# A change to a kernel

A Trainium2 kernel in raw Bass for eight cores. Each change is traced through the code before it is run; then its result is given, and at the end why.

## The inputs

From the reference program:

~~~python
D_MODEL = 1024
BATCH = 8
SEQ = 2048
DEPTH = 2
N_MIXERS = 2
N_LAYERS_A = (DEPTH + 1) // 2
N_LAYERS_B = DEPTH // 2
D_CONV = D_MODEL
CONV_WIDTH = 31
HEAD_DIM = 64
N_HEADS_B = D_MODEL // HEAD_DIM
D_ATTN = N_HEADS_B * HEAD_DIM
DILATED_GROUPS = ((128, 1), (512, 4), (2048, 16))
N_GROUPS = len(DILATED_GROUPS)
BLOCK = 128
IN_COLS_B = N_GROUPS * 3 * D_ATTN + D_ATTN
NORM_EPS = 1e-6
NEG_INF = -1e30
def setup_inputs(seed: int = 0) -> dict:
    key = jax.random.key(seed)
    ks = jax.random.split(key, 16)
    f32 = jnp.float32
    nrm = lambda k, shape, s: jax.random.normal(k, shape, f32) * s
    return {
        "x": nrm(ks[0], (BATCH, SEQ, D_MODEL), 1.0),
        "c": nrm(ks[1], (BATCH, D_MODEL), 1.0),
        "norm_g": 1.0 + nrm(ks[2], (DEPTH, D_MODEL), 0.05),
        "ada_w": nrm(ks[3], (DEPTH, D_MODEL, 3 * D_MODEL), D_MODEL ** -0.5),
        "ada_b": nrm(ks[4], (DEPTH, 3 * D_MODEL), 0.02),
        "a_w_in": nrm(ks[5], (N_LAYERS_A, D_MODEL, 3 * D_CONV), D_MODEL ** -0.5),
        "a_conv_w": nrm(ks[6], (N_LAYERS_A, CONV_WIDTH, D_CONV), CONV_WIDTH ** -0.5),
        "a_conv_b": nrm(ks[7], (N_LAYERS_A, D_CONV), 0.02),
        "a_ln_g": 1.0 + nrm(ks[8], (N_LAYERS_A, D_CONV), 0.05),
        "a_ln_b": nrm(ks[9], (N_LAYERS_A, D_CONV), 0.02),
        "a_w_out": nrm(ks[10], (N_LAYERS_A, D_CONV, D_MODEL), D_CONV ** -0.5),
        "b_w_in": nrm(ks[11], (N_LAYERS_B, D_MODEL, IN_COLS_B), D_MODEL ** -0.5),
        "b_q_norm": 1.0 + nrm(ks[12], (N_LAYERS_B, N_GROUPS, HEAD_DIM), 0.05),
        "b_k_norm": 1.0 + nrm(ks[13], (N_LAYERS_B, N_GROUPS, HEAD_DIM), 0.05),
        "b_w_out": nrm(ks[14], (N_LAYERS_B, D_ATTN, D_MODEL), D_ATTN ** -0.5),
    }
~~~

## The kernel

This version passes the check below. Parts that the changes do not touch are left out, as marked.

~~~python
import numpy as np
import concourse.bass as bass
import concourse.mybir as mybir
from concourse.bass_utils import run_bass_kernel_spmd
F32 = mybir.dt.float32
BF16 = mybir.dt.bfloat16
AF = mybir.ActivationFunctionType
ALU = mybir.AluOpType
S = 2048
D = 1024
NT = 16
DILS = (1, 4, 16)
EPS = 1e-6
KW = 31
NVEC = 48 + 8 + 8 + 128 + 9
V_NG = (0, 8)
V_SHB = (16, 32)
V_SCB = (24, 40)
V_LNG, V_LNB = 48, 56
V_CONVB = 64
V_QG = 192
V_KG = V_QG + 6
SEMS = (
    "vecs_in", "cT_in", "cst_in", "consts_set", "silu_c", "sc2h", "screp", "gq8",
    "mod_mm", "modT", "modA", "later_mm", "gate",
    "ss", "std", "rstd_x", "xn_pool", "xn_dve", "hT_tr", "hT_raw", "hT_act", "hT_dve",
    "ag_mm", "sig", "u", "taps_pool", "taps_dve", "conv_mm", "c", "c_moved", "csq", "s1_mm", "s2_mm", "s1", "s2",
    "mu", "mu2", "var", "lnvar", "rstd_c", "nmr",
    "z0_mm", "sz0", "cn", "cnm", "sn", "uz", "wo0_in", "out_mm", "og", "x_add",
    "v_ones", "item_mm", "sq", "nrm_mm", "ln_q", "rstd_q", "qk", "vt", "turn_mm", "v",
    "sz1", "s_mm", "pexp", "pmask", "pv_mm", "ln_den", "rden", "onum", "uT", "wo1_in",
)
class Arena:
    def __init__(self, nc, nbytes):
        self.nbytes = nbytes
        self.t = nc.alloc_sbuf_tensor("arena", [128, nbytes // 4], F32)
        self.tb = self.t.bitcast(BF16)
        self.off = 0
        self.limit = nbytes
    def reset(self, off=0):
        self.off = off
    def alloc(self, shape, dtype):
        n = 1
        for s_ in shape:
            n *= s_
        esz = 4 if dtype == F32 else 2
        nb = (n * esz + 31) // 32 * 32
        o = self.off
        self.off += nb
        assert self.off <= self.limit, f"arena overflow {self.off} > {self.limit}"
        if dtype == F32:
            ap = self.t[:, o // 4: o // 4 + n]
        else:
            ap = self.tb[:, o // 2: o // 2 + n]
        if len(shape) == 2:
            return ap.rearrange("p (a b) -> p a b", a=shape[0])
        if len(shape) == 3:
            return ap.rearrange("p (a b c) -> p a b c", a=shape[0], b=shape[1])
        return ap
def rem(q):
    return q // 4 + 4 * (q % 4)
CONV_LAG = 9
READ_AT = {4 * _cc + 5: _cc for _cc in range(8)}
Z_AHEAD, OUT_LAG, TURN_LAG = 6, 9, 22
TAIL = TURN_LAG + 8 * 2 + 5
LAST_TURN = 4
LATER = [(0, 2, j) for j in range(4)] + [(1, part, j) for part in range(3) for j in range(4)]
LATER_Z = {n: k for k, n in enumerate((1, 3, 5, 7, 8, 10, 11, 13, 14, 16, 17, 19))}
LATER_1 = {n: k + 12 for k, n in enumerate((4, 6, 8, 10))}
GATES_BEFORE = [0]
for _l, _part, _j in LATER:
    GATES_BEFORE.append(GATES_BEFORE[-1] + (1 if _part == 2 else 0))
LAG = 13
ITEMS = [(kind, 0, r) for r in range(4) for kind in "qkv"]
# ... lines 75 to 77 left out
NI = len(ITEMS)
def count_before(kinds):
    n = [0]
    for kind, _, _ in ITEMS:
        n.append(n[-1] + (1 if kind in kinds else 0))
    return n
QK_BEFORE, Z_BEFORE = count_before("qk"), count_before("z")
TURN0 = 17
V_ORDER = sorted([(TURN0 + k4, 1, 0, k4) for k4 in range(4)]
                 + [(i, 0, g, r) for i, (kind, g, r) in enumerate(ITEMS) if kind == "v" and g > 0])
V_DONE = {(g, b4): n + 1 for n, (_, _, g, b4) in enumerate(V_ORDER)}
WTILES = [(0, "q"), (0, "k"), (0, "v"), (0, "z"), (1, "q"), (1, "k"), (1, "v"), (2, "q"), (2, "k"), (2, "v")]
WT = {t: i for i, t in enumerate(WTILES)}
WT_LAST = [max(i for i, (kind, g, _) in enumerate(ITEMS) if (g, kind) == t) for t in WTILES]
PACKS = []
for _h in range(2):
    for _p in range(8):
        PACKS.append((_h, 0, None, [(kb, 256 if kb < 15 else 128, 256 * (kb % 2)) for kb in (2 * _p, 2 * _p + 1)]))
for _r in range(4):
    for _h in range(2):
# ... lines 98 to 100 left out
NP = len(PACKS)
NP0 = 16
NU = 6 * 4
NREG = 3
STEPS = 8 * NI + LAG + 4
NEARLY = 5
FIRST_OUT = STEPS - 2 * NEARLY + 1
def item_at(t):
    return divmod(t, NI) if 0 <= t < 8 * NI else None
def pack_at(a):
    return divmod(a, NP) if 0 <= a < 8 * NP else None
def build():
    nc = bass.Bass("TRN2", target_bir_lowering=False, dynamic_dma_scratch_size=4096)
    sem = {n: nc.alloc_semaphore(n) for n in SEMS}
    xy_moved = [nc.alloc_semaphore(f"xy_moved{i}") for i in range(NT)]
    gbias_in = [nc.alloc_semaphore(f"gbias_in{i}") for i in range(4)]
    ada_in = [nc.alloc_semaphore(f"ada_in{i}") for i in range(2)]
    later_in = [nc.alloc_semaphore(f"later_in{i}") for i in range(2)]
    w0s_in = [nc.alloc_semaphore(f"w0s_in{i}") for i in range(2)]
    w0z_in = [nc.alloc_semaphore(f"w0z_in{i}") for i in range(8)]
    u_moved = [nc.alloc_semaphore(f"u_moved{i}") for i in range(4)]
    uph_in = [nc.alloc_semaphore(f"uph_in{i}") for i in range(2)]
    c_out = [nc.alloc_semaphore(f"c_out{i}") for i in range(4)]
    taps_in = [nc.alloc_semaphore(f"taps_in{i}") for i in range(2)]
    st_out = nc.alloc_semaphore("st_out")
    st_in = [nc.alloc_semaphore(f"st_in{i}") for i in range(4)]
    em_in = [nc.alloc_semaphore(f"em_in{i}") for i in range(2)]
    w1_in = [nc.alloc_semaphore(f"w1_in{i}") for i in range(len(WTILES))]
    uT_out = [nc.alloc_semaphore(f"uT_out{i}") for i in range(4)]
    uT_in = [nc.alloc_semaphore(f"uT_in{i}") for i in range(7)]
    def dram(name, shape, kind="ExternalInput"):
        return nc.dram_tensor(name, list(shape), F32, kind=kind).ap()
    x_d = dram("x", [S, D])
    cT_d = dram("cT", [128, 8])
    vecs_d = dram("vecs", [128, NVEC])
    gateb_d = dram("gateb", [1, 2 * D])
    adaw_d = dram("ada_w", [24, 128, 2 * D])
    w0_d = dram("w0", [8, 128, 2 * D])
    w0z_d = dram("w0z", [8, 128, D])
    taps_d = dram("taps", [8, 128, 16 * 3 * 16])
    wo0_d = dram("wo0", [D, D])
# ... lines 142 to 146 left out
    uT_d = nc.dram_tensor("uT_keep", [7, 128, S], BF16, kind="Internal").ap()
    u_d = nc.dram_tensor("conv_in", [8, 16, 128, 128], BF16, kind="Internal").ap()
    c_d = nc.dram_tensor("conv_out", [8, 128, 16, 128], BF16, kind="Internal").ap()
    st_d = nc.dram_tensor("conv_stats", [2, S], F32, kind="Internal").ap()
    x_c = x_d.rearrange("(i r) d -> r i d", r=16)
    y_c = y_d.rearrange("(i r) d -> r i d", r=16)
    xs = nc.alloc_sbuf_tensor("xs", [128, NT, D], F32)
    hT = nc.alloc_sbuf_tensor("hT", [128, 8, S], BF16)
    cst = nc.alloc_sbuf_tensor("cstb", [128, 392], BF16)
    ident = cst[:, 0:128]
    bdones = cst[:, 128:256]
    class_sum = cst[:, 256:384]
    pick = cst[:, 384:392]
    ones_f = nc.alloc_sbuf_tensor("ones_f", [128, 128], F32)
    vecs = nc.alloc_sbuf_tensor("vecs_s", [128, NVEC], F32)
    cT = nc.alloc_sbuf_tensor("cTs", [128, 8], F32)
    sc2 = nc.alloc_sbuf_tensor("sc2", [128, 8, 2], F32)
    sc2h_t = nc.alloc_sbuf_tensor("sc2h", [128, 8, 2], BF16)
    modT = nc.alloc_sbuf_tensor("modT", [128, 2, 16], F32)
    modA = nc.alloc_sbuf_tensor("modA", [128, 2, 8], F32)
    gate_rep = nc.alloc_sbuf_tensor("gate_rep", [128, 2, D], F32)
    ss = nc.alloc_sbuf_tensor("ss", [128, NT], F32)
    rs = nc.alloc_sbuf_tensor("rs", [128, NT], F32)
    gq8 = nc.alloc_sbuf_tensor("gq8", [128, 6], F32)
    epsb = nc.alloc_sbuf_tensor("epsb", [128, 1], F32)
    banks = [nc.alloc_psum_tensor(f"bank{i}", [128, 512], F32) for i in range(8)]
    bankb = [b.bitcast(BF16) for b in banks]
    ar = Arena(nc, (nc.sbuf_bytes_remaining - 64) // 32 * 32)
# ... lines 175 to 182 left out
    ar.limit = top
    ar.reset()
    xn0 = [ar.alloc([4, D], BF16) for _ in range(2)]
    sc2h = sc2h_t[:, :, :]
    adaslot = [[ar.alloc([8, 256], BF16) for _ in range(4)] for _ in range(2)]
    ar.reset()
    cTb = ar.alloc([8, S], BF16)
    zsl0 = [ar.alloc([8, 128], BF16) for _ in range(8)]
    mark0 = ar.off
    cph = ar.alloc([16, 128], BF16)
    csq = [ar.alloc([512], BF16) for _ in range(4)]
    wsl = [ar.alloc([8, 256], BF16) for _ in range(2)]
    ub = ar.alloc([16, 128], BF16)
    uph = [ar.alloc([16, 128], BF16) for _ in range(2)]
    taps = [ar.alloc([48, 16], BF16) for _ in range(2)]
    tapm = [ar.alloc([24, 16, 8], BF16) for _ in range(3)]
    sig = [ar.alloc([512], F32) for _ in range(2)]
    ar.reset(mark0)
    xn1 = ar.alloc([4, D], BF16)
    sqx = ar.alloc([D], BF16)
    S1 = ar.alloc([S], F32)
    S2 = ar.alloc([S], F32)
    t1 = ar.alloc([512], F32)
    og0 = ar.alloc([512], F32)
    t2 = [ar.alloc([512], F32) for _ in range(2)]
    st = t2[0].rearrange("p (a i) -> p a i", a=4)
    szt = [ar.alloc([512], BF16) for _ in range(4)]
    wo0s = ar.alloc([8, D], BF16)
    ar.reset()
    q0 = [ar.alloc([S], BF16) for _ in range(2)]
    k0 = ar.alloc([S], BF16)
    VT = ar.alloc([S], BF16)
    sqt = [ar.alloc([512], BF16) for _ in range(2)]
    sdt = [ar.alloc([512], F32) for _ in range(2)]
    qr = {(g, h): ar.alloc([NREG, 512], BF16) for g in (1, 2) for h in range(2)}
    kr = {g: ar.alloc([NREG, 512], BF16) for g in (1, 2)}
    w1sl = w1sl + [ar.alloc([8, 128], BF16) for _ in range(4)]
    assert ar.off <= mark0
    ar.reset(mark0)
    P0 = [ar.alloc([31 * 128], BF16) for _ in range(2)]
    uT = ar.alloc([S], BF16)
    Vt = [ar.alloc([16, 192], BF16) for _ in range(3)]
    Em = [ar.alloc([6, 256], BF16), top_em1]
    w1sl = w1sl + [ar.alloc([8, 128], BF16) for _ in range(2)]
    sz1 = gate_rep[:, 0, :].bitcast(BF16)
    PT_all = ar.alloc([4, 512], BF16)
    PT = [PT_all[:, i, :] for i in range(4)]
# ... lines 230 to 235 left out
    def sp_program(e):
        e.dma_start(out=vecs[:, :], in_=vecs_d).then_inc(sem["vecs_in"], 16)
        e.dma_start(out=cT[:, :], in_=cT_d).then_inc(sem["cT_in"], 16)
        for tt in range(NT):
            e.dma_start(out=xs[:, tt, :], in_=x_c[rem(tt)]).then_inc(xy_moved[tt], 16)
        for n in range(32 + CONV_LAG):
            cc, r = divmod(n, 4)
# ... lines 243 to 247 left out
            if co >= 0:
                e.wait_ge(sem["c"], 4 * co + j + 1)
                e.dma_start(out=c_d[co][:, 4 * j:4 * j + 4, :], in_=cph[:, 4 * j:4 * j + 4, :]).then_inc(c_out[j], 16)
            if n in (16, 18, 20, 22):
                l, half = divmod((n - 16) // 2, 2)
                e.dma_start(out=gate_rep[:, l, half * 512:half * 512 + 512],
                            in_=gateb_d[0:1, l * D + half * 512:l * D + half * 512 + 512].broadcast_to([128, 512])
                            ).then_inc(gbias_in[2 * l + half], 16)
            cb = READ_AT.get(n)
            if cb is not None:
                if cb >= 2:
                    e.wait_ge(sem["conv_mm"], 4 * (cb - 1))
                for k in range(4):
                    e.wait_ge(u_moved[k], 16 * (cb + 1))
                e.dma_start(out=uph[cb % 2][:, :, :], in_=u_d[cb].rearrange("q (a g) i -> (q a) g i", a=8)
                            ).then_inc(uph_in[cb % 2], 16)
        e.wait_ge(sem["rstd_c"], 1)
        e.wait_ge(sem["nmr"], 1)
        for k in range(2):
            e.dma_start(out=st_d[k].rearrange("(q i) -> q i", i=128), in_=st[0:128:8, 2 * k + 1, :]).then_inc(st_out, 16)
        e.wait_ge(st_out, 32)
        for r in range(4):
            for k, S_ in ((0, S2), (1, S1)):
                e.dma_start(out=S_[:, r * 512:(r + 1) * 512],
                            in_=st_d[k:k + 1, r * 512:(r + 1) * 512].broadcast_to([128, 512])).then_inc(st_in[r], 16)
        for hp in range(7):
            for r in range(4):
                e.wait_ge(sem["uT"], 8 * hp + 2 * r + 2)
                e.dma_start(out=uT_d[hp][:, r * 512:(r + 1) * 512], in_=uT[:, r * 512:(r + 1) * 512]).then_inc(uT_out[r], 16)
        e.wait_ge(sem["item_mm"], 8 * NI)
        for r in range(4):
            e.wait_ge(uT_out[r], 112)
        for hp in range(7):
            e.dma_start(out=hT[:, hp, :], in_=uT_d[hp]).then_inc(uT_in[hp], 16)
        for tt in range(NT):
            e.wait_ge(sem["x_add"], 32 + 2 * (tt + 1))
            e.dma_start(out=y_c[rem(tt)], in_=xs[:, tt, :]).then_inc(xy_moved[tt], 16)
        for tt in range(NT):
            e.wait_ge(xy_moved[tt], 32)
    def pe_program(e):
        hold = {b: None for b in range(8)}
        def take(b, s_, n):
            if hold[b] is not None:
                e.wait_ge(*hold[b])
            hold[b] = (sem[s_], n)
        def columns(slot, b, o):
            for blk in range(2):
                for dc in range(8):
                    mm = e.matmul(banks[b][:, o + 2 * blk:o + 2 * blk + 2], lhsT=slot[:, dc, 128 * blk:128 * blk + 128],
                                  rhs=sc2h[:, dc, :], start=(dc == 0), stop=(dc == 7))
            return mm
        def modulation(part):
            e.wait_ge(ada_in[part], 64)
            if part == 0:
                e.wait_ge(sem["sc2h"], 1)
            take(part, "modT", part + 1)
            for j in range(4):
                mm = columns(adaslot[part][j], part, 4 * j)
            mm.then_inc(sem["mod_mm"], 1)
        def later(k, b):
            l, part, j = LATER[k]
            e.wait_ge(later_in[k % 2], 16 * (k // 2 + 1))
            if part < 2:
                take(b, "modT", 2 + k - GATES_BEFORE[k] + 1)
                mm = columns(laterslot[k % 2 + 2 * (k // 12)], b, 0)
            else:
                if k == 0:
                    e.wait_ge(sem["screp"], 8)
                take(b, "gate", GATES_BEFORE[k] + 1)
                for dc in range(8):
                    mm = e.matmul(banks[b][:, 0:256], lhsT=screp[:, dc, :], rhs=laterslot[k % 2 + 2 * (k // 12)][:, dc, :],
# ... lines 319 to 363 left out
        def conv_tile(m):
            cc, j = divmod(m, 4)
            if j == 0:
                e.wait_ge(uph_in[cc % 2], 16 * (cc // 2 + 1))
            if m % 4 == 0:
                e.wait_ge(sem["taps_dve"], 2 * (m // 4 + 1))
            elif m % 4 == 2:
                e.wait_ge(sem["taps_pool"], m // 4 + 1)
            b = 4 + m % 2
            take(b, "c", m + 1)
            for k in range(4):
                g, o = 4 * j + k, 128 * k
                for shift in range(3):
                    mm = e.matmul(banks[b][:, o + shift:o + 128],
                                  lhsT=tapm[m // 2 % 3][:, 3 * (g % 8) + shift, :, :].rearrange("p a c -> p (a c)"),
                                  rhs=uph[cc % 2][:, g, 0:128 - shift], start=(shift == 0), stop=(shift == 2))
            mm.then_inc(sem["conv_mm"], 1)
        def conv_stats(m):
            e.wait_ge(sem["c"], m + 1)
            e.matmul(banks[6][:, :], lhsT=class_sum, rhs=cph[:, 4 * (m % 4):4 * (m % 4) + 4, :],
                     start=(m == 0), stop=(m == 31)).then_inc(sem["s1_mm"], 1)
            e.wait_ge(sem["csq"], m + 1)
            e.matmul(banks[7][:, :], lhsT=class_sum, rhs=csq[m % 4][:, :],
                     start=(m == 0), stop=(m == 31)).then_inc(sem["s2_mm"], 1)
        def z_tile(n):
            t4, cc = divmod(n, 8)
            if t4 == 0:
                e.wait_ge(w0z_in[cc], 16)
            take(n % 4, "sz0", n + 1)
            for dc in range(8):
                mm = e.matmul(banks[n % 4][:, :], lhsT=zsl0[cc][:, dc, :], rhs=hT[:, dc, t4 * 512:(t4 + 1) * 512],
                              start=(dc == 0), stop=(dc == 7))
            mm.then_inc(sem["z0_mm"], 1)
        def out_tile0(n):
            t4, tt = n // 8, n // 2
            if n % 8 == 0:
                e.wait_ge(sem["uz"], 8 * (t4 + 1))
            if n == 0:
                e.wait_ge(sem["wo0_in"], 128)
            pb = 4 + n % 2
            take(pb, "og", n + 1)
            for kc in range(8):
                mm = e.matmul(banks[pb][:, :], lhsT=cTb[:, kc, tt * 128:(tt + 1) * 128],
                              rhs=wo0s[:, kc, (n % 2) * 512:(n % 2 + 1) * 512], start=(kc == 0), stop=(kc == 7))
            mm.then_inc(sem["out_mm"], 1)
        for n in range(32 + CONV_LAG + 1):
            if n == CONV_LAG + 1:
                take(6, "s1", 1)
                take(7, "s2", 1)
            if n < 32:
                ag_tile(n)
            elif n < 36:
                z_tile(n - 32)
            if 0 <= n - CONV_LAG < 32:
                conv_tile(n - CONV_LAG)
            if n - CONV_LAG - 1 >= 0:
                conv_stats(n - CONV_LAG - 1)
        for n in range(4, 8):
            z_tile(n)
        for n in range(TAIL):
            if 0 <= n - OUT_LAG < 32:
                out_tile0(n - OUT_LAG)
            if 8 <= n + Z_AHEAD < 32:
                z_tile(n + Z_AHEAD)
            if n in LATER_Z:
                later(LATER_Z[n], 6 + LATER_Z[n] % 2)
            t4, k = divmod(n - TURN_LAG, 8)
            if 0 <= t4 < 3 and k < 4:
                transposes(1, t4, xn1, (2 * k, 2 * k + 1))
        def norm_sum(t):
            hp, it = divmod(t, NI)
            n = 24 * hp + QK_BEFORE[it]
            e.wait_ge(sem["sq"], n + 1)
            take(4, "ln_q", n + 1)
            e.matmul(banks[4][:, :], lhsT=bdones, rhs=sqt[n % 2][:, :], start=True, stop=True).then_inc(sem["nrm_mm"], 1)
        def has_norm(t):
            at = item_at(t)
            return at is not None and ITEMS[at[1]][0] in "qk"
        def project(t):
            hp, it = divmod(t, NI)
            kind, g, r = ITEMS[it]
            w = w1sl[WT[(g, kind)]]
            if it == 0 or (g, kind) not in [(g_, k_) for k_, g_, _ in ITEMS[:it]]:
                e.wait_ge(w1_in[WT[(g, kind)]], 16 * (hp + 1))
            if hp == 0 and it < 12:
                e.wait_ge(sem["hT_act"], 8 + 4 * (r + 1))
                e.wait_ge(sem["hT_dve"], 24 + 4 * (r + 1))
            b = it % 4
            if kind == "v" and g > 0:
                take(b, "v", 12 * hp + V_DONE[g, r])
                for blk in range(4):
                    first, last, by = (128 * blk, 128 * blk + 128, 1) if g == 1 else (blk, 512, 4)
                    for dc in range(8):
                        mm = e.matmul(banks[b][:, blk * 128:(blk + 1) * 128],
                                      lhsT=hT[:, dc, 512 * r + first:512 * r + last:by], rhs=w[:, dc, :],
                                      start=(dc == 0), stop=(dc == 7))
                    if blk == 2 and has_norm(t - 1):
                        norm_sum(t - 1)
            else:
                if kind == "v":
                    take(b, "vt", 4 * hp + r + 1)
                elif kind == "z":
                    take(b, "sz1", 4 * hp + Z_BEFORE[it] + 1)
                else:
                    take(b, "qk", 24 * hp + QK_BEFORE[it] + 1)
                for dc in range(8):
                    mm = e.matmul(banks[b][:, :], lhsT=w[:, dc, :], rhs=hT[:, dc, r * 512:(r + 1) * 512],
# ... lines 471 to 474 left out
        def turn(hp, k4):
            e.wait_ge(sem["vt"], 4 * hp + 4)
            b = 6 + k4 % 2
            take(b, "v", 12 * hp + V_DONE[0, k4])
            for i in range(4):
                o = (4 * k4 + i) * 128
                mm = e.transpose(out=bankb[b][:, i * 128:(i + 1) * 128], in_=VT[:, o:o + 128], identity=ident)
            mm.then_inc(sem["turn_mm"], 1)
# ... lines 483 to 498 left out
        def values(hp, a):
# ... lines 500 to 514 left out
            for kb, ncol, off in jobs:
                j = kb % 4
                out = bank[:, 128 * j:128 * j + ncol] if g == 1 else bank[:, j:512:4]
                mm = e.matmul(out, lhsT=Vt[g][:, kb, 64 * h:64 * h + 128], rhs=PT[n % 4][:, off:off + ncol],
                              start=False, stop=False, skip_group_check=True)
            mm.then_inc(sem["pv_mm"], 1)
        def out_part(n, heads):
            tt, half = divmod(n, 2)
            for kc in heads:
                src = hT[:, kc, :] if kc < 7 else uT
                mm = e.matmul(banks[n % 8][:, :], lhsT=src[:, 512 * (tt // 4) + tt % 4:512 * (tt // 4 + 1):4],
                              rhs=wo1s[kc][:, half * 512:(half + 1) * 512], start=(kc == 0), stop=(kc == 7))
            return mm
        def out_nearly(n):
            if n == 0:
                for kc in range(7):
                    e.wait_ge(uT_in[kc], 16)
                e.wait_ge(sem["wo1_in"], 128)
            take(n % 8, "og", 32 + n + 1)
            out_part(n, range(7))
        for t in range(STEPS):
# ... lines 536 to 543 left out
            at = pack_at(t - LAG - 2)
            if at and at[1] >= NP0:
                values(*at)
            if item_at(t) and 0 <= t % NI - TURN0 < 4:
                turn(t // NI, t % NI - TURN0)
            k, odd = divmod(t - FIRST_OUT, 2)
            if 0 <= k < NEARLY and not odd:
                out_nearly(k)
        e.wait_ge(sem["uT"], 64)
        for n in range(32):
            if n < NEARLY:
                mm = out_part(n, (7,))
            else:
                take(n % 8, "og", 32 + n + 1)
                mm = out_part(n, range(8))
            mm.then_inc(sem["out_mm"], 1)
    def act_program(e):
        def norm_square(l, tt, xnb):
            if l == 0:
                e.wait_ge(xy_moved[tt], 16)
            else:
                e.wait_ge(sem["x_add"], 2 * (tt + 1))
                if tt > 0:
                    e.wait_ge(sem["ss"], 16 + tt)
            e.activation(out=xnb, in_=xs[:, tt, :], func=AF.Square, accum_out=ss[:, tt:tt + 1]).then_inc(sem["ss"], 1)
        def norm_root(l, tg):
            ni = 4 * l + tg
            e.wait_ge(sem["ss"], 4 * (ni + 1))
            if ni == 0:
                e.wait_ge(sem["consts_set"], 2)
            e.activation(out=ss[:, tg * 4:tg * 4 + 4], in_=ss[:, tg * 4:tg * 4 + 4], func=AF.Sqrt,
                         scale=1.0 / D, bias=epsb[:, 0:1]).then_inc(sem["std"], 1)
        def norm_stats(tg, xnb):
            if tg >= 2:
                e.wait_ge(sem["hT_tr"], 8 * (tg - 1))
            for j in range(4):
                norm_square(0, 4 * tg + j, xnb[:, j, :])
            norm_root(0, tg)
        def hT_evict(tg, c):
            e.wait_ge(sem["hT_tr"], 32 + 8 * tg + c + 1)
            if tg == 0 and c == 0:
                e.wait_ge(sem["modA"], 2)
            e.activation(out=hT[:, c, tg * 512:(tg + 1) * 512], in_=banks[6 + c % 2][:, :], func=AF.Identity,
                         scale=modA[:, 1, c:c + 1], bias=modT[:, 1, c:c + 1]).then_inc(sem["hT_act"], 1)
        e.wait_ge(sem["cT_in"], 16)
        e.activation(out=sc2[:, :, 0], in_=cT[:, :], func=AF.Silu).then_inc(sem["silu_c"], 1)
        e.activation(out=sc2[:, :, 1], in_=cT[:, :], func=AF.Silu).then_inc(sem["silu_c"], 1)
        for tg in range(4):
            norm_stats(tg, xn0[tg % 2])
        def hT_scale(tg):
            if tg == 0:
                e.wait_ge(sem["modA"], 1)
            for c in (0, 4):
                dst = hT[:, c, tg * 512:(tg + 1) * 512]
                e.wait_ge(sem["hT_raw"], 8 * tg + c + 1)
                e.activation(out=dst, in_=dst, func=AF.Identity,
                             scale=modA[:, 0, c:c + 1], bias=modT[:, 0, c:c + 1]).then_inc(sem["hT_act"], 1)
        def rows_back(cc):
            for j in range(4):
                e.wait_ge(c_out[j], 16 * (cc + 1))
            e.dma_start(out=cTb[:, cc, :].rearrange("p (q i) -> p q i", q=16),
                        in_=c_d[cc].rearrange("(q a) g i -> (a g) q i", a=8)).then_inc(sem["c_moved"], 16)
        hT_scale(0)
        e.wait_ge(sem["vecs_in"], 16)
        for n in range(32 + CONV_LAG):
            if n < 3:
                hT_scale(n + 1)
            if n < 32:
                e.wait_ge(sem["ag_mm"], n + 1)
                if n >= 2:
                    e.wait_ge(sem["u"], n - 1)
                e.activation(out=sig[n % 2][:, :], in_=banks[2 + n % 2][:, :], func=AF.Sigmoid).then_inc(sem["sig"], 1)
            m = n - CONV_LAG
            if m >= 0:
                e.wait_ge(sem["c"], m + 1)
                if m >= 4:
                    e.wait_ge(sem["s2_mm"], m - 3)
                e.activation(out=csq[m % 4][:, :], in_=cph[:, 4 * (m % 4):4 * (m % 4) + 4, :].rearrange("p g i -> p (g i)"),
                             func=AF.Square).then_inc(sem["csq"], 1)
                if m >= 6 and m % 4 == 2:
                    rows_back(m // 4 - 1)
        def silu_z(n):
            e.wait_ge(sem["z0_mm"], n + 1)
            if n == 0:
                e.wait_ge(sem["conv_mm"], 32)
            if n >= 4:
                e.wait_ge(sem["uz"], n - 3)
            e.activation(out=szt[n % 4][:, :], in_=banks[n % 4][:, :], func=AF.Silu).then_inc(sem["sz0"], 1)
        def silu_c(n):
            cc = n % 8
            e.wait_ge(sem["cnm"], n + 1)
            e.activation(out=t2[n % 2][:, :], in_=t2[n % 2][:, :], func=AF.Silu,
                         scale=vecs[:, V_LNG + cc:V_LNG + cc + 1],
                         bias=vecs[:, V_LNB + cc:V_LNB + cc + 1]).then_inc(sem["sn"], 1)
        e.wait_ge(sem["var"], 1)
        e.activation(out=st[:, 1, :], in_=st[:, 1, :], func=AF.Ln, bias=epsb[:, 0:1], scale=1.0).then_inc(sem["lnvar"], 1)
        e.wait_ge(sem["lnvar"], 1)
        e.activation(out=st[:, 1, :], in_=st[:, 1, :], func=AF.Exp, scale=-0.5).then_inc(sem["rstd_c"], 1)
        rows_back(7)
        for n in range(4):
            silu_z(n)
        for n in range(TAIL):
            if n < 32:
                silu_c(n)
            if n >= 1 and n + 3 < 32:
                silu_z(n + 3)
            m = n - OUT_LAG - 2
            if 0 <= m < 32 and m % 2 == 0:
                norm_square(1, m // 2, sqx)
                if m % 8 == 6:
# ... lines 654 to 658 left out
        def rstd(hp, it):
            n = 24 * hp + QK_BEFORE[it]
            e.wait_ge(sem["nrm_mm"], n + 1)
            if n >= 2:
                e.wait_ge(sem["qk"], n - 1)
            e.activation(out=sdt[n % 2][:, :], in_=banks[4][:, :], func=AF.Ln,
                         scale=1.0 / 64, bias=epsb[:, 0:1]).then_inc(sem["ln_q"], 1)
            e.wait_ge(sem["ln_q"], n + 1)
            e.activation(out=sdt[n % 2][:, :], in_=sdt[n % 2][:, :], func=AF.Exp, scale=-0.5).then_inc(sem["rstd_q"], 1)
        def square(t, hp, it):
            n = 24 * hp + QK_BEFORE[it]
            e.wait_ge(sem["item_mm"], t + 1)
            if n >= 2:
                e.wait_ge(sem["nrm_mm"], n - 1)
            e.activation(out=sqt[n % 2][:, :], in_=banks[it % 4][:, :], func=AF.Square).then_inc(sem["sq"], 1)
        def gate(t, hp, r):
            e.wait_ge(sem["item_mm"], t + 1)
            if hp > 0 and r == 0:
                e.wait_ge(sem["uT"], 8 * hp)
            e.activation(out=sz1[:, r * 512:(r + 1) * 512], in_=banks[t % 4][:, :], func=AF.Silu).then_inc(sem["sz1"], 1)
        def exp_scores(hp, a):
# ... lines 680 to 686 left out
            else:
                n = NU * hp + a - NP0
                dst = PT[n % 4][:, 0:tot]
                if n >= 4:
                    e.wait_ge(sem["pv_mm"], n - 3)
            e.activation(out=dst, in_=banks[5][:, 0:tot], func=AF.Exp).then_inc(sem["pexp"], 1)
        def denominators(hp, a):
            h, g, r, jobs = PACKS[a]
            u = 8 * hp + 2 * r + h
            nlo, dlo = 64 * h, 64 - 64 * h
            e.wait_ge(sem["pv_mm"], NU * hp + a - NP0 + 1)
            if u >= 2:
                e.wait_ge(sem["onum"], u - 1)
            e.activation(out=rd[nlo:nlo + 64, :], in_=banks[6 + u % 2][dlo:dlo + 64, :], func=AF.Ln).then_inc(sem["ln_den"], 1)
            e.wait_ge(sem["ln_den"], u + 1)
            e.activation(out=rd[nlo:nlo + 64, :], in_=rd[nlo:nlo + 64, :], func=AF.Exp, scale=-1.0).then_inc(sem["rden"], 1)
# ... lines 703 to 724 left out
    def dve_program(e):
        def norm_rstd(l, tg, xnb):
# ... lines 727 to 729 left out
            if l == 0 or tg == 3:
                e.wait_ge(sem["rstd_x"], ni + 1)
                for j in (1, 3):
                    tt = tg * 4 + j
                    if l == 0:
                        e.wait_ge(xy_moved[tt], 16)
                    else:
                        e.wait_ge(sem["hT_tr"], 56)
                    e.tensor_scalar(out=xnb[:, j, :], in0=xs[:, tt, :], scalar1=rs[:, tt:tt + 1], scalar2=1.0,
                                    op0=ALU.mult, op1=ALU.mult).then_inc(sem["xn_dve"], 1)
        def modulation_gain(l):
            e.wait_ge(sem["modT"], (2, 10)[l])
            e.scalar_tensor_tensor(out=modA[:, l, :], in0=modT[:, l, 8:16], scalar=1.0, in1=vecs[:, V_NG[l]:V_NG[l] + 8],
                                   op0=ALU.add, op1=ALU.mult).then_inc(sem["modA"], 1)
        def modulation(part):
            e.wait_ge(sem["mod_mm"], part + 1)
            v = (V_SHB, V_SCB)[part][0]
            e.tensor_tensor(out=modT[:, 0, part * 8:(part + 1) * 8], in0=banks[part][:, 0:16:2],
                            in1=vecs[:, v:v + 8], op=ALU.add).then_inc(sem["modT"], 1)
# ... lines 749 to 765 left out
        for dc in range(8):
            e.tensor_scalar(out=screp[:, dc, :], in0=ones_f[:, :], scalar1=sc2[:, dc, 0:1],
                            scalar2=None, op0=ALU.mult).then_inc(sem["screp"], 1)
        e.wait_ge(sem["vecs_in"], 16)
        e.tensor_scalar(out=gq8[:, :], in0=vecs[:, V_QG:V_QG + 6], scalar1=0.125, scalar2=None,
                        op0=ALU.mult).then_inc(sem["gq8"], 1)
        def hT_evict(tg):
            for c in range(8):
                e.wait_ge(sem["hT_tr"], 8 * tg + c + 1)
                e.tensor_copy(out=hT[:, c, tg * 512:(tg + 1) * 512], in_=bankb[4 + c % 4][:, 0:512]
                              ).then_inc(sem["hT_raw"], 1)
        def hT_scale(tg):
            for c in (1, 2, 3, 5, 6, 7):
                dst = hT[:, c, tg * 512:(tg + 1) * 512]
                e.wait_ge(sem["hT_raw"], 8 * tg + c + 1)
                e.tensor_scalar(out=dst, in0=dst, scalar1=modA[:, 0, c:c + 1], scalar2=modT[:, 0, c:c + 1],
                                op0=ALU.mult, op1=ALU.add).then_inc(sem["hT_dve"], 1)
        for tg in range(4):
            norm_rstd(0, tg, xn0[tg % 2])
# ... lines 785 to 790 left out
        def tap_matrix(k, part):
            cc = k // 2
            if part == 0:
                e.wait_ge(taps_in[cc % 2], 16 * (cc // 2 + 1))
                if k == 0:
                    e.wait_ge(sem["cst_in"], 16)
                if k >= 3:
                    e.wait_ge(sem["conv_mm"], 2 * (k - 2))
            rows = taps[cc % 2][:, 12 * part:12 * part + 12, :].rearrange("p a q -> p (a q)")
            e.tensor_tensor(out=tapm[k % 3][:, 12 * part:12 * part + 12, :, :].rearrange("p a q c -> p (a q) c"),
                            in0=rows[:, :, None].broadcast_to([128, 192, 8]),
                            in1=pick[:, None, :].broadcast_to([128, 192, 8]), op=ALU.mult).then_inc(sem["taps_dve"], 1)
        for n in range(32 + CONV_LAG):
            if n < 3:
                hT_scale(n + 1)
            if n < 32:
# ... lines 807 to 810 left out
                e.tensor_tensor(out=ub[:, 4 * r:4 * r + 4, :].rearrange("p q i -> p (q i)"), in0=banks[n % 2][:, :],
                                in1=sig[n % 2][:, :], op=ALU.mult).then_inc(sem["u"], 1)
            m = n - CONV_LAG
            if m >= 0:
# ... lines 815 to 821 left out
                e.tensor_tensor(out=cph[:, 4 * j:4 * j + 4, :], in0=banks[4 + m % 2][:, :].rearrange("p (g i) -> p g i", g=4),
                                in1=bias[:, :, None].broadcast_to([128, 4, 128]), op=ALU.add).then_inc(sem["c"], 1)
            k, part = divmod(n - 5, 4)
            if n >= 5 and k < 8 and part < 2:
                tap_matrix(2 * k, part)
        for k, b in ((0, 6), (1, 7)):
            e.wait_ge(sem[("s1_mm", "s2_mm")[k]], 32)
            if k == 0:
                e.wait_ge(sem["conv_mm"], 32)
            e.tensor_reduce(out=st[:, k, :], in_=banks[b][:, :].rearrange("p (s i) -> p i s", s=4),
                            axis=mybir.AxisListType.X, op=ALU.add).then_inc(sem[("s1", "s2")[k]], 1)
        e.wait_ge(sem["s1"], 1)
        e.tensor_scalar(out=st[:, 0, :], in0=st[:, 0, :], scalar1=1.0 / D, scalar2=None, op0=ALU.mult).then_inc(sem["mu"], 1)
        e.wait_ge(sem["mu"], 1)
        e.tensor_tensor(out=st[:, 2, :], in0=st[:, 0, :], in1=st[:, 0, :], op=ALU.mult).then_inc(sem["mu2"], 1)
        e.wait_ge(sem["mu2"], 1)
        e.wait_ge(sem["s2"], 1)
        e.scalar_tensor_tensor(out=st[:, 1, :], in0=st[:, 1, :], scalar=1.0 / D, in1=st[:, 2, :],
                               op0=ALU.mult, op1=ALU.subtract).then_inc(sem["var"], 1)
        e.wait_ge(sem["rstd_c"], 1)
        e.scalar_tensor_tensor(out=st[:, 3, :], in0=st[:, 0, :], scalar=-1.0, in1=st[:, 1, :],
                               op0=ALU.mult, op1=ALU.mult).then_inc(sem["nmr"], 1)
        def normalised(n):
            t4, cc = divmod(n, 8)
            cols = slice(t4 * 512, (t4 + 1) * 512)
            if cc == 0:
                e.wait_ge(st_in[t4], 32)
            if n == 0:
                e.wait_ge(sem["c_moved"], 128)
            if n >= 1:
                e.wait_ge(sem["cnm"], n)
            e.tensor_tensor(out=t1[:, :], in0=cTb[:, cc, cols], in1=S2[:, cols], op=ALU.mult).then_inc(sem["cn"], 1)
        def normalised_sum(n):
            cols = slice(n // 8 * 512, (n // 8 + 1) * 512)
            e.wait_ge(sem["cn"], n + 1)
            if n >= 2:
                e.wait_ge(sem["uz"], n - 1)
            e.tensor_tensor(out=t2[n % 2][:, :], in0=t1[:, :], in1=S1[:, cols], op=ALU.add).then_inc(sem["cnm"], 1)
        def gate_product(n):
            t4, cc = divmod(n, 8)
            e.wait_ge(sem["sn"], n + 1)
            e.wait_ge(sem["sz0"], n + 1)
            e.tensor_tensor(out=cTb[:, cc, t4 * 512:(t4 + 1) * 512], in0=t2[n % 2][:, :], in1=szt[n % 4][:, :],
                            op=ALU.mult).then_inc(sem["uz"], 1)
        def hT_evict1(tg, c):
            e.wait_ge(sem["hT_tr"], 32 + 8 * tg + c + 1)
            if tg == 0 and c == 1:
                e.wait_ge(sem["modA"], 2)
            e.tensor_scalar(out=hT[:, c, tg * 512:(tg + 1) * 512], in0=banks[6 + c % 2][:, :],
                            scalar1=modA[:, 1, c:c + 1], scalar2=modT[:, 1, c:c + 1],
                            op0=ALU.mult, op1=ALU.add).then_inc(sem["hT_dve"], 1)
        def gated_out(n):
            half = n % 2
            e.wait_ge(sem["out_mm"], n + 1)
            if n == 0:
                e.wait_ge(sem["gate"], 4)
            else:
                e.wait_ge(sem["x_add"], n)
            e.tensor_tensor(out=og0[:, :], in0=banks[4 + n % 2][:, :],
                            in1=gate_rep[:, 0, half * 512:(half + 1) * 512], op=ALU.mult).then_inc(sem["og"], 1)
        def residual(n):
            tt, half = divmod(n, 2)
            e.wait_ge(sem["og"], n + 1)
            e.tensor_tensor(out=xs[:, tt, half * 512:(half + 1) * 512], in0=og0[:, :],
                            in1=xs[:, tt, half * 512:(half + 1) * 512], op=ALU.add).then_inc(sem["x_add"], 1)
        for n in range(TAIL):
            m = n - OUT_LAG
# ... lines 889 to 906 left out
        def block_order(ap, r):
            return ap.rearrange("p (b r l) -> p r b l", r=4, l=32)[:, r]
        def scale(t, hp, it):
# ... lines 910 to 924 left out
            def place(whole, ring):
                if g == 0:
                    return block_order(whole, r)
                dst = ring[:, (4 * hp + r) % NREG, :]
                return dst if g == 1 else dst.rearrange("p (j i) -> p j i", j=4)
            if kind == "k":
                e.scalar_tensor_tensor(out=place(k0, kr.get(g)), in0=i0, scalar=vecs[:, V_KG + g:V_KG + g + 1], in1=i1,
                                       op0=ALU.mult, op1=ALU.mult).then_inc(sem["qk"], 1)
            else:
                e.scalar_tensor_tensor(out=place(q0[0], qr.get((g, 0))), in0=i0, scalar=gq8[:, g:g + 1], in1=i1,
                                       op0=ALU.mult, op1=ALU.mult)
                e.scalar_tensor_tensor(out=place(q0[1], qr.get((g, 1))), in0=i0, scalar=gq8[:, 3 + g:4 + g], in1=i1,
                                       op0=ALU.mult, op1=ALU.mult).then_inc(sem["qk"], 1)
        def vt_tile(t, hp, r):
            e.wait_ge(sem["item_mm"], t + 1)
            if hp > 0:
                e.wait_ge(sem["turn_mm"], 4 * hp)
            e.tensor_copy(out=block_order(VT, r), in_=banks[t % 4][:, :].rearrange("p (b l) -> p b l", l=32)
                          ).then_inc(sem["vt"], 1)
        def keep_values(src, hp, g, r):
            if hp > 0:
                e.wait_ge(sem["pv_mm"], NU * (hp - 1) + (NU if g == 0 else 6 * (r + 1)))
            v4 = Vt[g][:, 4 * r:4 * r + 4, :].rearrange("p b (x c) -> p b x c", c=64)[:, :, 0:3:2, :]
            e.tensor_copy(out=v4, in_=src.rearrange("p (b x c) -> p b x c", b=4, x=2)).then_inc(sem["v"], 1)
        def mask(hp, a):
# ... lines 950 to 955 left out
            if g == 2:
                pt = pt.rearrange("p (j c) -> p j c", j=4)
                e.tensor_tensor(out=pt, in0=pt, in1=em[:, None, 0:128].broadcast_to([128, 4, 128]),
                                op=ALU.mult).then_inc(sem["pmask"], 1)
            elif jobs[1][1] == 256:
                pt = pt.rearrange("p (j c) -> p j c", j=2)
                e.tensor_tensor(out=pt, in0=pt, in1=em[:, None, :].broadcast_to([128, 2, 256]),
                                op=ALU.mult).then_inc(sem["pmask"], 1)
            else:
                e.tensor_tensor(out=pt[:, 0:256], in0=pt[:, 0:256], in1=em, op=ALU.mult)
                e.tensor_tensor(out=pt[:, 256:384], in0=pt[:, 256:384], in1=em[:, 0:128],
                                op=ALU.mult).then_inc(sem["pmask"], 1)
        def gated(hp, a):
            h, g, r, jobs = PACKS[a]
# ... lines 970 to 975 left out
            e.tensor_tensor(out=ot[lo:lo + 64, :], in0=banks[6 + u % 2][lo:lo + 64, :], in1=rd[lo:lo + 64, :],
                            op=ALU.mult).then_inc(sem["onum"], 1)
            e.wait_ge(sem["onum"], u + 1)
            if u % 8 == 0:
# ... lines 980 to 982 left out
            e.tensor_tensor(out=uT[lo:lo + 64, cols], in0=ot[lo:lo + 64, :], in1=sz1[lo:lo + 64, cols],
                            op=ALU.mult).then_inc(sem["uT"], 1)
        for t in range(STEPS):
            at = item_at(t - 1)
# ... lines 987 to 1012 left out
        for n in range(33):
            if n < 32:
# ... lines 1015 to 1018 left out
                e.tensor_tensor(out=og1[n % 2][:, :], in0=banks[n % 8][:, :],
                                in1=gate_rep[:, 1, half * 512:(half + 1) * 512], op=ALU.mult).then_inc(sem["og"], 1)
            if n >= 1:
                tt, half = divmod(n - 1, 2)
                e.wait_ge(sem["og"], 32 + n)
                e.tensor_tensor(out=xs[:, tt, half * 512:(half + 1) * 512], in0=og1[(n - 1) % 2][:, :],
                                in1=xs[:, tt, half * 512:(half + 1) * 512], op=ALU.add).then_inc(sem["x_add"], 1)
    def pool_program(e):
        def load_later(k):
            if k >= 2:
                e.wait_ge(sem["later_mm"], k - 1)
            l, part, j = LATER[k]
            e.dma_start(out=laterslot[k % 2 + 2 * (k // 12)], in_=adaw_d[12 * l + 4 * part + j].rearrange("p (c n) -> p c n", c=8)
                        ).then_inc(later_in[k % 2], 16)
        def norm_scale(l, tg, xnb):
            ni = 4 * l + tg
            e.wait_ge(sem["rstd_x"], ni + 1)
            if l == 1 and tg > 0:
                e.wait_ge(sem["hT_tr"], 32 + 8 * tg)
            for j in ((0, 2) if l == 0 or tg == 3 else (0, 1, 2, 3)):
                tt = tg * 4 + j
                if l == 0:
                    e.wait_ge(xy_moved[tt], 16)
                e.tensor_scalar(out=xnb[:, j, :], in0=xs[:, tt, :], scalar1=rs[:, tt:tt + 1], scalar2=1.0,
                                op0=ALU.mult, op1=ALU.mult).then_inc(sem["xn_pool"], 1)
        e.dma_start(out=cst[:, :], in_=cst_d).then_inc(sem["cst_in"], 16)
        e.memset(ones_f[:, :], 1.0).then_inc(sem["consts_set"], 1)
        e.memset(epsb[:, :], EPS).then_inc(sem["consts_set"], 1)
        def load_ada(part):
            for j in range(4):
                e.dma_start(out=adaslot[part][j], in_=adaw_d[4 * part + j].rearrange("p (c n) -> p c n", c=8)
                            ).then_inc(ada_in[part], 16)
        def load_w(cc):
            if cc >= 2:
                e.wait_ge(sem["ag_mm"], 4 * (cc - 1))
            e.dma_start(out=wsl[cc % 2][:, :, :], in_=w0_d[cc].rearrange("p (c n) -> p c n", c=8)).then_inc(w0s_in[cc % 2], 16)
        def load_taps(cc):
            if cc >= 2:
                e.wait_ge(sem["taps_pool"], cc - 1)
                e.wait_ge(sem["taps_dve"], 2 * (cc - 1))
            e.dma_start(out=taps[cc % 2][:, :, :], in_=taps_d[cc].rearrange("p (a b) -> p a b", a=48)).then_inc(taps_in[cc % 2], 16)
        def tap_matrix(k):
            cc = k // 2
            e.wait_ge(taps_in[cc % 2], 16 * (cc // 2 + 1))
            if k == 1:
                e.wait_ge(sem["cst_in"], 16)
            if k >= 3:
                e.wait_ge(sem["conv_mm"], 2 * (k - 2))
            rows = taps[cc % 2][:, 24:48, :].rearrange("p a q -> p (a q)")
            e.tensor_tensor(out=tapm[k % 3][:, :, :, :].rearrange("p a q c -> p (a q) c"),
                            in0=rows[:, :, None].broadcast_to([128, 384, 8]),
                            in1=pick[:, None, :].broadcast_to([128, 384, 8]), op=ALU.mult).then_inc(sem["taps_pool"], 1)
        load_w(0)
        load_taps(0)
# ... lines 1073 to 1075 left out
                load_ada(tg)
        load_w(1)
        load_taps(1)
        for cc in range(8):
            if cc + 2 < 8:
                load_w(cc + 2)
            tap_matrix(2 * cc + 1)
            if cc >= 6:
                load_later(cc - 6)
            if cc + 2 < 8:
                load_taps(cc + 2)
            if cc == 0:
                e.wait_ge(sem["ag_mm"], 1)
            e.dma_start(out=zsl0[cc][:, :, :], in_=w0z_d[cc].rearrange("p (c n) -> p c n", c=8)).then_inc(w0z_in[cc], 16)
        def load_w1(hp, i):
            e.dma_start(out=w1sl[i][:, :, :], in_=w1_d[hp, i].rearrange("p (c n) -> p c n", c=8)).then_inc(w1_in[i], 16)
        e.wait_ge(sem["conv_mm"], 32)
        e.wait_ge(sem["u"], 32)
        e.wait_ge(st_in[0], 32)
        for kc in range(8):
            if kc == 4:
                load_later(2)
                load_later(3)
            e.dma_start(out=wo0s[:, kc, :], in_=wo0_d[kc * 128:(kc + 1) * 128, :]).then_inc(sem["wo0_in"], 16)
        for k in range(4, 12):
            load_later(k)
        e.wait_ge(sem["later_mm"], 12)
        for i in range(4):
            load_w1(0, i)
        for t4 in range(4):
            norm_scale(1, t4, xn1)
        e.wait_ge(sem["x_add"], 32)
        load_later(12)
        load_later(13)
        e.dma_start(out=Em[0][:, :, :], in_=emask_d[0].rearrange("p (a b) -> p a b", a=6)).then_inc(em_in[0], 16)
        for g in range(3):
            e.memset(Vt[g][:, :, 64:128], 1.0).then_inc(sem["v_ones"], 1)
# ... lines 1113 to 1130 left out
        def _(e):
            pe_program(e)
        @block.scalar
        def _(e):
            act_program(e)
        @block.vector
        def _(e):
            dve_program(e)
        @block.gpsimd
        def _(e):
            pool_program(e)
        @block.sync
        def _(e):
            sp_program(e)
    return nc
def _pp(v):
    return np.ascontiguousarray(np.asarray(v, np.float32).reshape(8, 128).T)
def _prep_shared(inp):
# ... lines 1149 to 1157 left out
    vecs[:, V_CONVB:V_CONVB + 128] = np.tile(cb, (16, 1))
# ... lines 1159 to 1185 left out
    cst[:, 384:392] = np.tile(np.eye(8, dtype=np.float32), (16, 1))
# ... lines 1187 to 1209 left out
def _get_nc():
    if "nc" not in _cache:
        _cache["nc"] = build()
    return _cache["nc"]
# ... lines 1214 to 1227 left out
~~~

## The check

Each version is built for the chip and then run in the instruction-level simulator with its race detector on. The run must end, and the outputs must be finite and agree with the reference within bounds. A version can fail by a data race, a semaphore race, a deadlock, NaN or inf, wrong values, a read of memory that it has not written, or a refusal by the build. The simulator fills memory that was never written with NaN and refuses most reads of bytes that still belong to an earlier tile.

## Change 1, to the kernel above

~~~diff
--- before.py
+++ after.py
@@ -25,7 +25,7 @@
     "mod_mm", "modT", "modA", "later_mm", "gate",
     "ss", "std", "rstd_x", "xn_pool", "xn_dve", "hT_tr", "hT_raw", "hT_act", "hT_dve",
     "ag_mm", "sig", "u", "taps_pool", "taps_dve", "conv_mm", "c", "c_moved", "csq", "s1_mm", "s2_mm", "s1", "s2",
-    "mu", "mu2", "var", "lnvar", "rstd_c", "nmr",
+    "mu", "mu2", "var", "lnvar", "rstd_c", "nmr", "row_set", "spread_mm", "spread",
     "z0_mm", "sz0", "cn", "cnm", "sn", "uz", "wo0_in", "out_mm", "og", "x_add",
     "v_ones", "item_mm", "sq", "nrm_mm", "ln_q", "rstd_q", "qk", "vt", "turn_mm", "v",
     "sz1", "s_mm", "pexp", "pmask", "pv_mm", "ln_den", "rden", "onum", "uT", "wo1_in",
@@ -120,6 +120,7 @@
     w0z_in = [nc.alloc_semaphore(f"w0z_in{i}") for i in range(8)]
     u_moved = [nc.alloc_semaphore(f"u_moved{i}") for i in range(4)]
     uph_in = [nc.alloc_semaphore(f"uph_in{i}") for i in range(2)]
+    last_moved = nc.alloc_semaphore("last_moved")
     c_out = [nc.alloc_semaphore(f"c_out{i}") for i in range(4)]
     taps_in = [nc.alloc_semaphore(f"taps_in{i}") for i in range(2)]
     st_out = nc.alloc_semaphore("st_out")
@@ -199,13 +200,14 @@
     sig = [ar.alloc([512], F32) for _ in range(2)]
     ar.reset(mark0)
     xn1 = ar.alloc([4, D], BF16)
-    sqx = ar.alloc([D], BF16)
+    sqx_f = ar.alloc([512], F32)
+    sqx = sqx_f.bitcast(BF16)
     S1 = ar.alloc([S], F32)
     S2 = ar.alloc([S], F32)
     t1 = ar.alloc([512], F32)
     og0 = ar.alloc([512], F32)
     t2 = [ar.alloc([512], F32) for _ in range(2)]
-    st = t2[0].rearrange("p (a i) -> p a i", a=4)
+    st = sqx_f.rearrange("p (a i) -> p a i", a=4)
     szt = [ar.alloc([512], BF16) for _ in range(4)]
     wo0s = ar.alloc([8, D], BF16)
     ar.reset()
@@ -266,7 +268,7 @@
         for k in range(2):
             e.dma_start(out=st_d[k].rearrange("(q i) -> q i", i=128), in_=st[0:128:8, 2 * k + 1, :]).then_inc(st_out, 16)
         e.wait_ge(st_out, 32)
-        for r in range(4):
+        for r in range(1, 4):
             for k, S_ in ((0, S2), (1, S1)):
                 e.dma_start(out=S_[:, r * 512:(r + 1) * 512],
                             in_=st_d[k:k + 1, r * 512:(r + 1) * 512].broadcast_to([128, 512])).then_inc(st_in[r], 16)
@@ -418,6 +420,11 @@
                 conv_tile(n - CONV_LAG)
             if n - CONV_LAG - 1 >= 0:
                 conv_stats(n - CONV_LAG - 1)
+        for k in range(2):
+            e.wait_ge(sem["row_set"], k + 1)
+            take(6 + k, "spread", k + 1)
+            e.matmul(banks[6 + k][:, :], lhsT=ones_f[:, :], rhs=(t1, og0)[k][:, :], start=True, stop=True
+                     ).then_inc(sem["spread_mm"], 1)
         for n in range(4, 8):
             z_tile(n)
         for n in range(TAIL):
@@ -563,6 +570,8 @@
                 e.wait_ge(xy_moved[tt], 16)
             else:
                 e.wait_ge(sem["x_add"], 2 * (tt + 1))
+                if tt == 0:
+                    e.wait_ge(st_out, 32)
                 if tt > 0:
                     e.wait_ge(sem["ss"], 16 + tt)
             e.activation(out=xnb, in_=xs[:, tt, :], func=AF.Square, accum_out=ss[:, tt:tt + 1]).then_inc(sem["ss"], 1)
@@ -602,7 +611,8 @@
             for j in range(4):
                 e.wait_ge(c_out[j], 16 * (cc + 1))
             e.dma_start(out=cTb[:, cc, :].rearrange("p (q i) -> p q i", q=16),
-                        in_=c_d[cc].rearrange("(q a) g i -> (a g) q i", a=8)).then_inc(sem["c_moved"], 16)
+                        in_=c_d[cc].rearrange("(q a) g i -> (a g) q i", a=8)
+                        ).then_inc(sem["c_moved"] if cc < 7 else last_moved, 16)
         hT_scale(0)
         e.wait_ge(sem["vecs_in"], 16)
         for n in range(32 + CONV_LAG):
@@ -838,16 +848,28 @@
         e.wait_ge(sem["s2"], 1)
         e.scalar_tensor_tensor(out=st[:, 1, :], in0=st[:, 1, :], scalar=1.0 / D, in1=st[:, 2, :],
                                op0=ALU.mult, op1=ALU.subtract).then_inc(sem["var"], 1)
+        def class_rows(k, row, dst):
+            e.tensor_tensor(out=dst.rearrange("p (q i) -> p q i", q=4), in0=st[:, row:row + 1, :].broadcast_to([128, 4, 128]),
+                            in1=ident[:, 0:32:8][:, :, None].broadcast_to([128, 4, 128]), op=ALU.mult).then_inc(sem["row_set"], 1)
         e.wait_ge(sem["rstd_c"], 1)
+        class_rows(0, 1, t1)
         e.scalar_tensor_tensor(out=st[:, 3, :], in0=st[:, 0, :], scalar=-1.0, in1=st[:, 1, :],
                                op0=ALU.mult, op1=ALU.mult).then_inc(sem["nmr"], 1)
+        e.wait_ge(sem["nmr"], 1)
+        class_rows(1, 3, og0)
+        for k, S_ in ((0, S2), (1, S1)):
+            e.wait_ge(sem["spread_mm"], k + 1)
+            e.tensor_copy(out=S_[:, 0:512], in_=banks[6 + k][:, :]).then_inc(sem["spread"], 1)
         def normalised(n):
             t4, cc = divmod(n, 8)
             cols = slice(t4 * 512, (t4 + 1) * 512)
-            if cc == 0:
+            if cc == 0 and t4 > 0:
                 e.wait_ge(st_in[t4], 32)
             if n == 0:
-                e.wait_ge(sem["c_moved"], 128)
+                e.wait_ge(sem["spread"], 2)
+                e.wait_ge(sem["c_moved"], 112)
+            if n == 7:
+                e.wait_ge(last_moved, 16)
             if n >= 1:
                 e.wait_ge(sem["cnm"], n)
             e.tensor_tensor(out=t1[:, :], in0=cTb[:, cc, cols], in1=S2[:, cols], op=ALU.mult).then_inc(sem["cn"], 1)
@@ -1091,7 +1113,7 @@
             e.dma_start(out=w1sl[i][:, :, :], in_=w1_d[hp, i].rearrange("p (c n) -> p c n", c=8)).then_inc(w1_in[i], 16)
         e.wait_ge(sem["conv_mm"], 32)
         e.wait_ge(sem["u"], 32)
-        e.wait_ge(st_in[0], 32)
+        e.wait_ge(sem["spread"], 2)
         for kc in range(8):
             if kc == 4:
                 load_later(2)
~~~

### Trace

1. The hunks, in order.
 - SEMS gains `row_set`, `spread_mm`, `spread`.
 - `last_moved` is a new semaphore.
 - `sqx` becomes a BF16 view of `sqx_f` ([512] F32), and `st` moves from `t2[0]` to `sqx_f`.
 - SP broadcasts S1/S2 for r = 1..3 only.
 - PE adds two F32 matmuls into banks 6 and 7, with `lhsT=ones_f` and `rhs` `t1`, then `og0`.
 - ACT's `norm_square(1, 0)` adds a wait on `st_out`.
 - `rows_back(7)` signals `last_moved`, not `c_moved`.
 - DVE adds `class_rows`, two copies into S2/S1 columns 0:512, and new waits in `normalised`.
 - Pool waits on `spread` 2 in place of `st_in[0]` 32 ahead of `wo0s`.

2. Space. `sqx` was 1024 × 2 = 2048 bytes and `sqx_f` is 512 × 4 = 2048, so every later offset is unchanged. `sqx_f.bitcast(BF16)` on a slice has the form of `gate_rep[:, 0, :].bitcast(BF16)` and yields [128, 1024]. Semaphores: 74 in SEMS plus about 75 others, below the 256 on the core, of which some are reserved.

3. Offsets from mark0, conv phase: cph 0–4096, csq to 8192, wsl[0] to 12288, wsl[1] to 16384, ub to 20480, uph[0] to 24576, uph[1] to 28672, taps[0] to 30208, taps[1] to 31744, tapm to 50176, sig to 54272. Second layout: xn1 0–8192, sqx_f to 10240, S1 to 18432, S2 to 26624, t1 to 28672, og0 to 30720, t2[0] to 32768.

4. Can `st` now overwrite `wsl[0]` in use? The first write to st is the `tensor_reduce` with k = 0, after `s1_mm` 32 and `conv_mm` 32. The matmuls of `ag_tile` precede the last conv tiles on PE, and the tensor engine page has matmuls complete in program order. Pool's loads into wsl feed those matmuls; ag_tile's own waits are left out. Nothing later loads wsl.

5. Can `t1` or `og0` overwrite live conv data? t1 lies on uph[1] and og0 on taps[0]/taps[1]. `class_rows` runs on DVE after `conv_mm` 32. PE's conv tile 30 waited `taps_pool` 8 and tile 28 waited `taps_dve` 16, so both readers of taps are done; uph[1] had its last reader in tile 31. Both are free.

6. S1/S2 columns 0:512 lie at 10240–12288 (wsl[0]) and 18432–20480 (ub). ub is read by DMAs under `u_moved`. SP's read of block 7 waits `u_moved[k]` 128 on all four, then `uph_in`, then PE, then `conv_mm` 32. That chain reaches DVE ahead of the copy.

7. Who else touches st's new bytes? SP's two DMAs read rows 1 and 3 and raise `st_out` to 32. ACT writes `sqx` first in `norm_square(1, 0, sqx)`, and `if tt == 0: e.wait_ge(st_out, 32)` holds it. For DVE's own reads, `x_add` 2 comes from later DVE instructions, behind `row_set` → PE → `spread_mm`, which DVE awaited. The move is covered.

8. Values. `ident[:, 0:32:8]` picks columns 0, 8, 16, 24, so dst[p, q, i] = st[p, row, i] when p = 8q, else 0. The ones matmul sums over p and gives st[8q, row, i] at column 128q + i on every partition. The old path stored `st[0:128:8, 2k+1, :]` as (q i) and broadcast columns 0:512, which are q = 0..3. Row 1 goes to S2 (k = 0) and row 3 to S1 (k = 1), as in the SP loop. Is there a zero times NaN from unused partitions? The reduce writes all 128 rows. class_sum's content is left out; an all-zero column would give variance 0 and a finite value through eps. Nothing printed makes those rows non-finite.

9. Operand legality. The `tensor_tensor` mixes F32 and BF16 in SBUF, as `gate_product` does; all operands start at partition 0. The matmul is F32 by F32, 512 columns, one 2 KiB bank, and the PSUM output is F32. DVE copies PSUM to SBUF with one PSUM input. The size-1 middle axis of `st[:, row:row+1, :]` is broadcast as `gateb_d[0:1, ...]` is on its own axis.

10. Who writes `ones_f` and `ident` before the new reads? Pool's memset raises `consts_set`; ACT's `norm_root` waited 2, then raised `rstd_c` later in its queue, which DVE awaits, and `row_set` carries that to PE. `cst_in` was awaited by DVE in `tap_matrix` with k = 0.

11. Banks 6 and 7. The holds are ("s1", 1) and ("s2", 1) from n = CONV_LAG + 1 = 10. `take(6 + k, "spread", k + 1)` waits for those and replaces them. The statistics group ended at m = 31 with stop, and the new matmuls start fresh. `later(0, 6)` then waits `spread` 1 and `later(1, 7)` waits 2. DVE copying bank 6 while PE writes bank 7 touches different banks.

12. DVE hazards. `class_rows(0)` reads row 1 after `rstd_c`; `class_rows(1)` reads row 3 after `nmr` 1. `normalised(0)` overwrites t1 after `spread_mm` 2 and reads S2 after `spread` 2; `normalised_sum(0)` reads S1 later. `gated_out(0)` overwrites og0 after `spread_mm` 2. t2[0] is first written by `normalised_sum(0)`, after `conv_mm` 32.

13. `c_moved`. rows_back in the loop runs at m = 6, 10, ..., 30, giving cc 0..6, seven × 16 = 112: the whole sum, so the wait cannot pass on part of a later DMA. cc = 7 is first read at n = 7, after `last_moved` 16; n = 15, 23, 31 follow on the same engine. `gate_product` for cc < 7 touches other rows of cTb.

14. Deadlock? PE blocks on `row_set` 1 after its last `conv_stats`. DVE needs `rstd_c`; ACT reaches Ln and Exp after its csq loop, ahead of `rows_back(7)` and `silu_z`. From PE, ACT's loop needs only work issued already. `row_set` 2 needs `nmr`, DVE's own. Then `z_tile(4)` waits `sz0` 1, from ACT's `silu_z(0)`, which needs `z0_mm` 1 from n = 32 and `c_out` from SP, issued before SP waits on `rstd_c`. Pool waits `spread` 2 and is needed by `out_tile0(0)` at n = 9 and by `later(2)`. `load_later(2)` needs `later_mm` 1, from PE at n = 1. No cycle.

15. Did the lost `st_in[0]` wait protect wo0s? wo0s spans 38912–55296, over tapm and sig only; `conv_mm` 32 and `u` 32 stand. S1/S2 do not reach there. `st_in[0]` has no remaining printed waiter, and `st_in[1..3]` still reach 32 each.

16. Semaphore races. `row_set`, `spread` are raised by DVE alone, `spread_mm` by PE alone, each in order. `st_out` 32 is the complete total of two DMAs, so the additional waiter on ACT is sound.

17. The riskiest new access is ACT's write of sqx over st while SP's stores may be reading it; `e.wait_ge(st_out, 32)` closes it. Next is the reuse of t1 and og0 as matmul operands, closed by the `spread_mm` waits. No fault remains in the printed lines; the residual doubt is in left-out code and the one F32 matmul. The forecast is a pass.

Verdict before the run: it passes the check (chance of passing: 90 in 100).

### Result

The version passed the check.

## Why change 1 passed

A near version failed with a data race:

~~~text
RaceCondition: Single-core race (core 0)
WRITE(arena) without proper synchronization with prior op READ(arena) that updates st_out to 16, but this WRITE only waited on st_out >= 0. The prior op is SDMA packets on HWDGE queue of SP (qSPDynamicHW) engines 0,1,2,3,4,5,6,7,8,9,10,11,12,13,14,15 (#94 on engine 0).
Prior Instruction I-18328 :  SP DMACopy out=[dt.float32@conv_stats_set:[[128, 16], [1, 128]]] in=[dt.float32@arena_set+20096:[[231808, 16], [1, 128]]] queue=qSPDynamicHW mode=Copy oob_is_err=True cce_op=AluOpType.bypass single_packet=False ant_dge_precooked=False  update:S[st_out]+=16
[cut]
~~~

From that version to this one:

~~~diff
--- before.py
+++ after.py
@@ -201,5 +201,6 @@
     ar.reset(mark0)
     xn1 = ar.alloc([4, D], BF16)
-    sqx = ar.alloc([D], BF16)
+    sqx_f = ar.alloc([512], F32)
+    sqx = sqx_f.bitcast(BF16)
     S1 = ar.alloc([S], F32)
     S2 = ar.alloc([S], F32)
@@ -207,5 +208,5 @@
     og0 = ar.alloc([512], F32)
     t2 = [ar.alloc([512], F32) for _ in range(2)]
-    st = t2[0].rearrange("p (a i) -> p a i", a=4)
+    st = sqx_f.rearrange("p (a i) -> p a i", a=4)
     szt = [ar.alloc([512], BF16) for _ in range(4)]
     wo0s = ar.alloc([8, D], BF16)
@@ -570,4 +571,6 @@
             else:
                 e.wait_ge(sem["x_add"], 2 * (tt + 1))
+                if tt == 0:
+                    e.wait_ge(st_out, 32)
                 if tt > 0:
                     e.wait_ge(sem["ss"], 16 + tt)
~~~

The place most exposed is the memory holding the statistics while SP stores them to `st_d`. Before change 1, `normalised(0)` waited `st_in[0]` 32. SP issued those broadcasts only after `e.wait_ge(st_out, 32)`, so `normalised_sum(0)` could not write `t2[0]`, where `st` lay, before the stores had read it. Change 1 drops that wait for t4 = 0.

It therefore moves `st` to `sqx_f`. The next writer there is ACT's `norm_square(1, 0, sqx)`, held by `if tt == 0: e.wait_ge(st_out, 32)`. Two increments of 16 make 32, so both reads are finished.

The near version kept `st = t2[0]` and had no such ACT wait. Its message names an SP read at float offset 20096, raising `st_out` to 16, against a write that waited `st_out >= 0`. `cTb` and `zsl0` give mark0 = 32768 + 16384 = 49152 bytes; adding 30720 for `t2[0]` and 512 for row 1 gives 80384 = 4 × 20096. The read is of `t2[0]`. The writer is cut from the message; it is likely `normalised_sum(0)` on DVE.

The rule comes from the message and the code, and the DMA page agrees: only the full completion count shows that a transfer has finished.

The trace in hindsight. The forecast was right. Step 7 decided it: it found `sqx` as the next writer over `st` and closed it with `st_out` 32. Step 12 lists `t2[0]` as safe but does not say that the removed `st_in[0]` wait had protected its old use as `st`; step 15 examines only Pool's separate wait on `st_in[0]`, and only for `wo0s`.

One false step: step 17, "the one F32 matmul"; the loop `for k in range(2)` issues two, as step 1 says.

Step 4 leans on `ag_tile`, and step 8 on the `class_sum` content, both left out. The pass settles the open doubts in the simulator about the F32 matmuls and about finite values on the unused partitions; no chip run is shown.

To carry over. When a change drops a wait on a later DMA, list each earlier DMA read which that wait also covered, and check that the next writer of those bytes is still ordered after the read, as here by a wait, directly or through a chain of waits, for the read's full completion count.
